# A change to a kernel

A Trainium2 kernel in Tile for eight cores. Each change is traced through the code before it is run; then its result is given, and at the end why.

## The inputs

From the reference program:

~~~python
D_MODEL = 1024
BATCH = 1
SEQ = 512
DEPTH = 2
CTX_LEN = 256
GRID_W = 64
N_MIXERS = 2
N_LAYERS_A = (DEPTH + 1) // 2
N_LAYERS_B = DEPTH // 2
BRANCH_WIDTH = D_MODEL
DA_HEAD_DIM = 64
DA_HEADS = BRANCH_WIDTH // (2 * DA_HEAD_DIM)
DA_QK_WIDTH = DA_HEADS * 2 * DA_HEAD_DIM
DA_IN_WIDTH = 2 * DA_QK_WIDTH + 2 * BRANCH_WIDTH
GQ_HEAD_DIM = 128
GQ_HEADS = BRANCH_WIDTH // GQ_HEAD_DIM
GQ_KV_HEADS = 2
GQ_Q_WIDTH = GQ_HEADS * GQ_HEAD_DIM
GQ_KV_WIDTH = GQ_KV_HEADS * GQ_HEAD_DIM
GQ_IN_WIDTH = GQ_Q_WIDTH + 2 * GQ_KV_WIDTH + BRANCH_WIDTH
ROPE_THETA = 10000.0
Q_BLOCK = 128
NORM_EPS = 1e-6
kernel_name = "hybrid_diffattn_gqa_prefix_backbone"
_drawn_inputs = setup_float32
def setup_float32(seed: int = 0) -> dict:
    key = jax.random.key(0)
    ks = jax.random.split(key, 16)
    f32 = jnp.float32
    D = D_MODEL
    s_in = D ** -0.5
    return {
        "x": jax.random.normal(ks[0], (BATCH, SEQ, D), f32),
        "c": jax.random.normal(ks[1], (BATCH, D), f32),
        "ctx": jax.random.normal(ks[2], (BATCH, CTX_LEN, D), f32),
        "c_ctx": jax.random.normal(ks[3], (D,), f32),
        "ada_w": jax.random.normal(ks[4], (DEPTH, D, 3 * D), f32) * (0.5 * s_in),
        "ada_b": jax.random.normal(ks[5], (DEPTH, 3 * D), f32) * 0.01,
        "pre_g": 1.0 + 0.05 * jax.random.normal(ks[6], (DEPTH, D), f32),
        "post_g": 1.0 + 0.05 * jax.random.normal(ks[7], (DEPTH, D), f32),
        "w_out": jax.random.normal(ks[8], (DEPTH, BRANCH_WIDTH, D), f32) * (BRANCH_WIDTH ** -0.5),
        "a_w_in": jax.random.normal(ks[9], (N_LAYERS_A, D, DA_IN_WIDTH), f32) * s_in,
        "a_lambda": jax.random.normal(ks[10], (N_LAYERS_A, 4, DA_HEAD_DIM), f32) * 0.1,
        "a_subln_g": 1.0 + 0.05 * jax.random.normal(ks[11], (N_LAYERS_A, 2 * DA_HEAD_DIM), f32),
        "b_w_in": jax.random.normal(ks[12], (N_LAYERS_B, D, GQ_IN_WIDTH), f32) * s_in,
        "b_qk_g": 1.0 + 0.05 * jax.random.normal(ks[13], (N_LAYERS_B, 2, GQ_HEAD_DIM), f32),
    }
def setup_float32(seed=0):
    import zlib
    import numpy as np
    out = dict(_drawn_inputs(seed))
    spreads = {}
    factors = {'post_g': 2.771, 'a_subln_g': 3.446, 'b_qk_g': 8.0}
    for name, (base, spread) in spreads.items():
        noise = np.random.default_rng([zlib.crc32(name.encode()), seed]).standard_normal(out[name].shape)
        drawn = base * np.exp(spread * noise) if base else spread * noise
        out[name] = __import__('jax').numpy.asarray(drawn.astype(out[name].dtype))
    for name, factor in factors.items():
        out[name] = (out[name] * factor).astype(out[name].dtype)
    return out
def setup_inputs():
    return {k: jnp.asarray(v).astype(jnp.bfloat16) for k, v in setup_float32(0).items()}
~~~

## The kernel

This version passes the check below.

~~~python
import contextlib
import math
import numpy as np
import concourse.bass as bass
from concourse import mybir
BF = mybir.dt.bfloat16
FP = mybir.dt.float16
F32 = mybir.dt.float32
AF = mybir.ActivationFunctionType
OP = mybir.AluOpType
AX = mybir.AxisListType
EPS = 1e-6
CORES = ("core_a", "core_b", "hbm")
def input_shard_spec():
    return {"ada_w": (None, None, CORES), "x": (None, CORES, None), "ctx": (None, CORES, None)}
def _rot(width):
    half = width // 2
    m = np.zeros((128, 128), np.float32)
    for base in range(0, 128, width):
        for d in range(half):
            m[base + d, base + half + d] = -1.0
            m[base + half + d, base + d] = 1.0
    return m.T
def _tables(head_dim):
    tok = np.arange(512)
    rows, cols = tok // 64, tok % 64
    ad = head_dim // 2
    fr = 10000.0 ** (-np.arange(0, ad, 2, dtype=np.float32) / ad)
    ang = np.concatenate([rows[:, None] * fr, cols[:, None] * fr], -1)
    reps = 128 // ang.shape[1]
    return np.tile(np.cos(ang), (1, reps)).T, np.tile(np.sin(ang), (1, reps)).T
def kernel(tc, ins, outs):
    nc = tc.nc
    out = outs[0]
    V, A, G, PE, SY = nc.vector, nc.scalar, nc.gpsimd, nc.tensor, nc.sync
    groups = [list(range(8))]
    ident_np = np.eye(128, dtype=np.float16)
    cosA, sinA = _tables(64)
    byrow = (np.arange(128) % 32 < 16)[:, None]
    tabA_np = np.concatenate([_rot(64)] + [
        f for t in (cosA, sinA)
        for f in (np.where(byrow, t[:, ::64], 1.0), np.where(byrow, 1.0, t[:, :64]))], 1).astype(np.float16)
    cosB, sinB = _tables(128)
    tabB = np.zeros((8, 128, 192), np.float32)
    for r in range(8):
        tabB[r, :, 0:64] = cosB[:, 64 * r : 64 * r + 64]
        tabB[r, :, 64:96] = 1.0
        tabB[r, :, 96:160] = sinB[:, 64 * r : 64 * r + 64]
    pair_np = (np.arange(128)[:, None] % 64 == np.arange(128)[None, :] % 64).astype(np.float32)
    ident_d = nc.inline_tensor(ident_np, name="ident_d")
    tabA_d = nc.inline_tensor(tabA_np, name="taba_d")
    rotB_d = nc.inline_tensor(_rot(128).astype(np.float16), name="rotb_d")
    tabB_d = nc.inline_tensor(tabB.reshape(1024, 192).astype(np.float16), name="tabb_d")
    pair_d = nc.inline_tensor(pair_np, name="pair_d")
    with tc.sbuf_pool(name="sb", bufs=1) as sb, tc.psum_pool(name="ps", bufs=1) as psp:
        def T(shape, dt, name, **kw):
            return sb.tile(shape, dt, name=name, **kw)
        def PP(shape, dt=F32, name="pp"):
            return psp.tile(shape, dt, name=name, tag="pp", bufs=2)
        def PS(shape, dt=F32, name="pS"):
            return psp.tile(shape, dt, name=name, tag="pS", bufs=2)
        def PO(shape, dt=F32, name="po"):
            return psp.tile(shape, dt, name=name, tag="po", bufs=1)
        def PM(shape, dt=F32, name="pm"):
            return psp.tile(shape, dt, name=name, tag="pm", bufs=1)
        modall0 = T([128, 24, 2], F32, "modall0")
        modall1 = T([128, 24, 2], F32, "modall1")
        oall = T([128, 8, 96], FP, "oall")
        kall = T([128, 8, 192], FP, "kall")
        vall = T([128, 6, 256], FP, "vall")
        hX = [T([128, 4, 512], FP, f"hX{c}", tag=f"hX{c}") for c in range(2)]
        hC = T([128, 8, 256], FP, "hC", tag="hC")
        fin = [T([128, 8, 256], BF, f"fin{h}") for h in range(2)]
        c16 = T([16, 128], BF, "c16")
        ident = T([128, 128], FP, "ident")
        with tc.collective(
            replica_groups=groups,
            shared_outs=[modall0[:], modall1[:], oall[:], kall[:], vall[:], fin[0][:], fin[1][:], hX[0][:], hX[1][:], hC[:]],
            sems=10,
        ) as cc, contextlib.ExitStack() as es:
            es.enter_context(tc.manual_schedule())
            def bc(ap, shape):
                return ap.to_broadcast(shape)
            def exch(k, dst, src, acquire, **pat):
                n = cc.remote_dma_broadcast_einops(dst, src, remote_sem=cc.sems[k], **pat)
                cc.wait_inc(cc.sems[k], n, acquire=[acquire])
            aw = [T([128, 8, 384], BF, f"aw{l}") for l in range(2)]
            vrows = T([83, 128], BF, "vrows")
            lam_in = T([128, 2, 2, 64], BF, "lam_in")
            win = ins["a_w_in"].rearrange("o (k p) c -> p (o k) c", p=128)
            wb = ins["b_w_in"].rearrange("o (k p) c -> p (o k) c", p=128)
            wa = [T([128, 8, 128], BF, f"wa{s}", tag=f"wa{s}") for s in range(4)]
            tabA = T([128, 272], FP, "tabA")
            tabF = T([128, 2, 512], FP, "tabF", tag="t2c")
            xo = T([96, 1024], BF, "xo")
            wo = [T([128, 8, 1024], BF, "wo0"), None]
            wkv = T([128, 8, 512], BF, "wkv")
            rotB = T([128, 128], FP, "rotB")
            tabBs = T([128, 2, 96], FP, "tabBs")
            pairm = T([128, 128], F32, "pairm")
            wq = T([128, 8, 1024], BF, "wq")
            wz = T([128, 8, 1024], BF, "wz")
            identb = T([128, 128], BF, "identb")
            onesw = T([128, 512], BF, "onesw")
            ones = onesw[:, 0:128]
            onesh = T([128, 64], FP, "onesh")
            epsc = T([128, 1], F32, "epsc")
            lnc = T([128, 1], F32, "lnc")
            b40 = T([128, 1], F32, "b40")
            SY.dma_start(out=xo[0:64, :], in_=ins["x"][0])
            A.dma_start(out=c16[8:16, :], in_=ins["c_ctx"].rearrange("(k p) -> k p", p=128))
            SY.dma_start(out=c16[0:8, :], in_=ins["c"].rearrange("o (k p) -> (o k) p", p=128))
            V.memset(ident[:], 0.0)
            aw_src = ins["ada_w"][0].rearrange("(k p) m -> p k m", p=128)
            A.dma_start(out=aw[0][:, 0:4, :], in_=aw_src[:, 0:4, :])
            SY.dma_start(out=aw[0][:, 4:8, :], in_=aw_src[:, 4:8, :])
            A.preload_act_table_set("natural_log_exp_and_others")
            V.memset(onesw[:], 1.0)
            V.memset(epsc[:], EPS)
            V.memset(b40[:], 40.0)
            V.memset(lnc[:], -0.5 * math.log(128.0))
            G.affine_select(out=ident[:], in_=ident[:], compare_op=OP.not_equal, fill=1.0, base=0,
                            pattern=[[-1, 128]], channel_multiplier=1)
            pid = nc.sync.partition_id()
            G.dma_start(out=xo[64:96, :], in_=ins["ctx"][0])
            G.dma_start(out=vrows[0:48, :], in_=ins["ada_b"].rearrange("l (k p) -> (l k) p", p=128))
            G.dma_start(out=vrows[48:64, :], in_=ins["pre_g"].rearrange("l (k p) -> (l k) p", p=128))
            G.dma_start(out=vrows[64:80, :], in_=ins["post_g"].rearrange("l (k p) -> (l k) p", p=128))
            G.dma_start(out=vrows[80:82, :], in_=ins["b_qk_g"].rearrange("o l p -> (o l) p"))
            G.dma_start(out=vrows[82:83, :], in_=ins["a_subln_g"][:, :])
            def load_wa(s):
                SY.dma_start(out=wa[s][:], in_=win[:, :, bass.ds(pid * 128 + s * 1024, 128)])
            load_wa(1)
            SY.dma_start(out=tabA[:], in_=tabA_d[:])
            def warm(n, m):
                p = PO([128, 512], name="warm")
                for _ in range(n):
                    PE.matmul(p[:, 0 : m.shape[-1]], ones, m, start=True, stop=True)
            warm(9, onesw[:])
            sc = T([16, 128], FP, "sc")
            zc = T([16, 128], F32, "zcc")
            ssx = T([96, 1], F32, "ssx")
            rsx = T([96, 1], F32, "rsx")
            dgx = T([96, 96], FP, "dgx")
            junkv = T([96, 1024], BF, "junkv", tag="t2b")
            RX, RC_ = slice(0, 64), slice(64, 96)
            def rs_ln(r):
                A.activation(rsx[r, :], ssx[r, :], AF.Ln, scale=1.0 / 1024, bias=epsc[r, :])
            def rs_exp(r):
                A.activation(rsx[r, :], rsx[r, :], AF.Exp, scale=-0.5)
                V.tensor_scalar(dgx[r, r], ident[r, r], rsx[r, :], None, op0=OP.mult)
            V.scalar_tensor_tensor(junkv[RX, :], xo[RX, :], 1.0, xo[RX, :], op0=OP.mult, op1=OP.mult,
                                   accum_out=ssx[RX, :])
            V.tensor_scalar(zc[:], c16[:], -40.0, None, op0=OP.max)
            rs_ln(RX)
            A.activation(zc[:], zc[:], AF.Exp, scale=-1.0)
            rs_exp(RX)
            A.activation(zc[:], zc[:], AF.Ln, bias=1.0)
            A.activation(zc[:], zc[:], AF.Exp, scale=-1.0)
            ph = [PP([128, 4, 64], name="ph") for _ in range(2)]
            for k in range(8):
                PE.matmul(ph[k // 4][:, k % 4, :], xo[RX, k * 128 : k * 128 + 128], dgx[RX, RX], start=True, stop=True)
            hsx = [T([128, 4, 64], FP, f"hsx{c}") for c in range(2)]
            V.tensor_copy(hsx[0][:], ph[0][:])
            V.tensor_tensor(sc[:], zc[:], c16[:], op=OP.mult)
            pt = PM([128, 16], FP)
            warm(3, onesw[:])
            PE.transpose(pt[:], sc[:], ident[0:16, 0:16])
            scT = T([128, 2, 8], FP, "scT")
            V.tensor_copy(scT[:].rearrange("p a b -> p (a b)"), pt[:])
            V.tensor_copy(hsx[1][:], ph[1][:])
            warm(2, onesw[:])
            A.activation(junkv[RC_, :], xo[RC_, :], AF.Square, accum_out=ssx[RC_, :])
            hsc = T([128, 8, 32], FP, "hsc")
            def ada(l, p):
                for m in range(3):
                    for k in range(8):
                        PE.matmul(p[:, m, :], aw[l][:, k, m * 128 : m * 128 + 128], scT[:, :, k],
                                  start=(k == 0), stop=(k == 7))
            def ada_send(l, dst, p):
                loc = T([128, 3, 2], F32, f"modloc{l}")
                V.tensor_copy(loc[:], p[:])
                exch(l, dst[:].rearrange("p (r m) v -> p r (m v)", r=8), loc[:].rearrange("p m v -> p (m v)"),
                     dst[:], repeat="R p f -> S p R f")
                return loc
            def hx(sem, dst, src):
                exch(sem, dst, src, dst, repeat="R p k t -> S p k R t")
            hx(7, hX[0][:].rearrange("p k (r t) -> p k r t", r=8), hsx[0][:])
            pada0 = PM([128, 3, 2])
            ada(0, pada0)
            warm(3, onesw[:])
            rs_ln(RC_)
            rs_exp(RC_)
            loc0 = ada_send(0, modall0, pada0)
            V.tensor_copy(wa[0][0:1, 0, 0:1], loc0[0:1, 0, 0:1])
            load_wa(0)
            G.memset(onesh[:], 1.0)
            for i, f in enumerate((tabA[:, 128:200], tabA[:, 200:272])):
                G.tensor_tensor(tabF[:, i, :].rearrange("p (r c) -> p r c", r=8), bc(f[:, 0:8].unsqueeze(2), [128, 8, 64]),
                                bc(f[:, 8:72].unsqueeze(1), [128, 8, 64]), op=OP.mult)
                if i == 0:
                    hx(8, hX[1][:].rearrange("p k (r t) -> p k r t", r=8), hsx[1][:])
            V.tensor_copy(identb[:], ident[:])
            pv = PM([128, 83], BF)
            PE.transpose(pv[:], vrows[:], identb[0:83, 0:83])
            vT = T([128, 83], F32, "vT")
            V.tensor_copy(vT[:], pv[:])
            phc = PS([128, 8, 32], name="phc")
            for k in range(8):
                PE.matmul(phc[:, k, :], xo[64:96, k * 128 : k * 128 + 128], dgx[64:96, 64:96], start=True, stop=True)
            A.activation(hsc[:], phc[:], AF.Copy)
            hx(9, hC[:].rearrange("p k (r t) -> p k r t", r=8), hsc[:])
            for w_ in (2, 3):
                G.tensor_copy(wa[w_][0:1, 0, 0:1], hsc[0:1, 0, 0:1])
            load_wa(2)
            load_wa(3)
            G.dma_start(out=lam_in[:].rearrange("p a b c -> p (a b c)"),
                        in_=ins["a_lambda"].rearrange("o a b -> (o a b)").partition_broadcast(128))
            warm(2, onesw[:])
            SY.dma_start(out=aw[1][:], in_=ins["ada_w"][1].rearrange("(k p) m -> p k m", p=128))
            SY.dma_start(out=rotB[:], in_=rotB_d[:])
            SY.dma_start(out=tabBs[:].rearrange("p a b -> p (a b)"), in_=tabB_d[bass.ds(pid * 128, 128), :])
            SY.dma_start(out=pairm[:], in_=pair_d[:])
            SY.dma_start(out=wo[0][:], in_=ins["w_out"][0].rearrange("(k p) d -> p k d", p=128))
            SY.dma_start(out=wkv[:], in_=wb[:, :, 1024:1536])
            SY.dma_start(out=wq[:, 0:4], in_=wb[:, 0:4, 0:1024])
            def mods(l, src):
                m = T([128, 24, 2], F32, f"mod{l}")
                V.tensor_tensor(m[:], src[:], bc(vT[:, 24 * l : 24 * l + 24].unsqueeze(2), [128, 24, 2]), op=OP.add)
                s = T([128, 8, 2], F32, f"scl{l}")
                V.scalar_tensor_tensor(s[:], m[:, 8:16, :], 1.0,
                                       bc(vT[:, 48 + 8 * l : 56 + 8 * l].unsqueeze(2), [128, 8, 2]),
                                       op0=OP.add, op1=OP.mult)
                g = T([128, 8, 2], F32, f"gp{l}")
                G.tensor_tensor(g[:], m[:, 16:24, :], bc(vT[:, 64 + 8 * l : 72 + 8 * l].unsqueeze(2), [128, 8, 2]),
                                op=OP.mult)
                return m, s, g
            def spread(src, name):
                t = T([128, 8, 96], FP, name)
                G.tensor_copy(t[:, :, 0:64], bc(src[:, :, 0:1], [128, 8, 64]))
                G.tensor_copy(t[:, :, 64:96], bc(src[:, :, 1:2], [128, 8, 32]))
                return t
            mod0, scl0, gp0 = mods(0, modall0)
            G0 = spread(gp0, "G0")
            hT = T([128, 8, 768], FP, "hT", tag="big16")
            rotA, cA, sA = tabA[:, 0:128], tabF[:, 0, :], tabF[:, 1, :]
            def modul(k, v):
                src = hX[k // 4][:, k % 4, :] if v == 0 else hC[:, k, :]
                dst = hT[:, k, 0:512] if v == 0 else hT[:, k, 512:768]
                if k % 3 == 2:
                    A.activation(dst, src, AF.Identity, scale=scl0[:, k, v : v + 1], bias=mod0[:, k, v : v + 1])
                else:
                    V.tensor_scalar(dst, src, scl0[:, k, v : v + 1], mod0[:, k, v : v + 1], op0=OP.mult, op1=OP.add)
            def pj(s, lo, hi, p, ks):
                for k in ks:
                    PE.matmul(p[:], wa[s][:, k, :], hT[:, k, lo:hi], start=(k == 0), stop=(k == 7))
            pkx = PP([128, 512], name="pkx")
            pqx = PP([128, 512], name="pqx")
            for k in range(4):
                modul(k, 0)
                pj(1, 0, 512, pkx, (k,))
            for k in range(4, 8):
                modul(k, 0)
                pj(1, 0, 512, pkx, (k,))
            pxo = PS([128, 8, 96], BF, name="pxo")
            for k in range(8):
                PE.transpose(pxo[:, k, :], xo[:, k * 128 : k * 128 + 128], identb[0:96, 0:96])
            xoT = T([128, 8, 96], FP, "xoT")
            A.activation(xoT[:], pxo[:], AF.Copy)
            sqx = T([128, 8, 96], BF, "sqx")
            G.tensor_tensor(sqx[:], xoT[:], xoT[:], op=OP.mult)
            pj(0, 0, 512, pqx, range(8))
            kT = T([128, 768], FP, "kT")
            qT = T([128, 768], FP, "qT")
            def rope_a(dst, p, scl, nm):
                e = T([128, 512], FP, f"qe{nm}")
                A.activation(e[:], p[:], AF.Copy, scale=scl)
                a = T([128, 512], FP, f"qa{nm}")
                V.tensor_tensor(a[:], e[:], cA, op=OP.mult)
                return e, a
            def rope_b(dst, ea, nm):
                e, a = ea
                r = PM([128, 512])
                PE.matmul(r[:], rotA, e[:], start=True, stop=True)
                b = T([128, 512], FP, f"qb{nm}")
                V.tensor_tensor(b[:], r[:], sA, op=OP.mult)
                V.tensor_tensor(dst[:, 0:512], a[:], b[:], op=OP.add)
            for k in range(8):
                modul(k, 1)
            ka_ = rope_a(kT, pkx, 1.0, "k")
            pc = PO([128, 256], name="pkc")
            pj(1, 512, 768, pc, range(8))
            rope_b(kT, ka_, "k")
            qa_ = rope_a(qT, pqx, 0.125, "q")
            A.activation(kT[:, 512:768], pc[:], AF.Copy)
            pc = PS([128, 256], name="pqc")
            pj(0, 512, 768, pc, range(8))
            A.activation(qT[:, 512:768], pc[:], AF.Copy, scale=0.125)
            lpr = T([128, 2, 64], F32, "lpr")
            G.tensor_tensor(lpr[:], lam_in[:, :, 0, :], lam_in[:, :, 1, :], op=OP.mult)
            lsm = T([128, 2], F32, "lsm")
            nlam = T([128, 1], F32, "nlam")
            lam_init = 0.8 - 0.6 * math.exp(0.0)
            gsub = T([128, 1], F32, "gsub")
            def lam():
                V.tensor_reduce(lsm[:], lpr[:], axis=AX.X, op=OP.add)
                A.activation(lsm[:], lsm[:], AF.Exp)
                V.scalar_tensor_tensor(nlam[:], lsm[:, 1:2], -lam_init, lsm[:, 0:1], op0=OP.add, op1=OP.subtract)
                V.tensor_scalar(gsub[:], vT[:, 82:83], 1.0 - lam_init, None, op0=OP.mult)
            gz = T([128, 768], FP, "gz")
            vt = T([128, 6, 128], FP, "vt")
            osend = T([128, 8, 96], FP, "osend")
            prob, sps = {}, {}
            def vproj(t0, nt, p, i0=0):
                for t in range(nt):
                    for k in range(8):
                        PE.matmul(p[:, i0 + t, :], hT[:, k, (t0 + t) * 128 : (t0 + t + 1) * 128], wa[2][:, k, :],
                                  start=(k == 0), stop=(k == 7))
            zv = T([128, 768], FP, "zv")
            zs = [T([128, 512], F32, "zsx", tag="t2a"), T([128, 256], F32, "zsc", tag="t2b")]
            zg = T([128, 768], FP, "zg")
            def zev(p, lo, hi):
                V.tensor_scalar(zv[:, lo:hi], p, -40.0, None, op0=OP.max)
            def zact(lo, hi, part):
                t = zs[0][:, lo:hi] if lo < 512 else zs[1][:]
                if part == 0:
                    A.activation(t, zv[:, lo:hi], AF.Exp, scale=-1.0)
                elif part == 1:
                    A.activation(t, t, AF.Ln, bias=1.0)
                else:
                    A.activation(zg[:, lo:hi], t, AF.Exp, scale=-1.0)
                    G.tensor_tensor(gz[:, lo:hi], zv[:, lo:hi], zg[:, lo:hi], op=OP.mult)
            kc, kx = [4, 5], [0, 1, 2, 3, 4, 5]
            KS = {0: kx, 1: kx, 2: kx, 3: kx, 4: kc, 5: kc}
            mxs = {}
            def S(qt, s):
                nk = len(KS[qt])
                lo = KS[qt][0] * 128
                p = PS([128, nk * 128])
                for c0 in range(0, nk * 128, 512):
                    c1 = min(c0 + 512, nk * 128)
                    PE.matmul(p[:, c0:c1], qT[s * 64 : s * 64 + 64, qt * 128 : qt * 128 + 128],
                              kT[s * 64 : s * 64 + 64, lo + c0 : lo + c1], start=True, stop=True)
                sps[qt, s] = p
            def MX(qt, s):
                mx = T([128, 1], F32, "mx", bufs=8)
                V.tensor_reduce(mx[:], sps[qt, s][:], axis=AX.X, op=OP.max, negate=True)
                mxs[qt, s] = mx
            def EX(qt, s):
                nk = len(KS[qt])
                if qt == 2:
                    e = T([128, 768], FP, f"probx{s}", tag=f"hX{s}")
                else:
                    e = T([128, nk * 128], FP, "prob", bufs=4) if nk == 6 else T([128, 256], FP, "probc", bufs=4)
                dn = T([128, 1], F32, "dn", bufs=8)
                A.activation(e[:, 0 : nk * 128], sps[qt, s][:], AF.Exp, bias=mxs[qt, s][:], accum_out=dn[:])
                prob[qt, s] = (e, dn)
            def RC(qt, s):
                e, dn = prob[qt, s]
                rc = T([128, 1], F32, "rc", bufs=8)
                V.reciprocal(rc[:], dn[:])
                dg = T([128, 128], FP, "dg", bufs=8)
                if s == 0:
                    G.tensor_scalar(dg[:], ident[:], rc[:], None, op0=OP.mult)
                else:
                    G.tensor_scalar(dg[:], ident[:], rc[:], nlam[:], op0=OP.mult, op1=OP.mult)
                prob[qt, s] = (e, dg)
            ats = {}
            def TT(qt, wide=False):
                nk = len(KS[qt])
                at = T([128, 768], FP, "at", bufs=2)
                pcs = []
                pw_ = PS([128, 768], name="patw") if wide else None
                for j0 in range(0, nk, 4):
                    j1 = min(j0 + 4, nk)
                    p = pw_[:, j0 * 128 : j1 * 128] if wide else PP([128, (j1 - j0) * 128], name="pat")[:]
                    for j in range(j0, j1):
                        for s in range(2):
                            e, dg = prob[qt, s]
                            PE.matmul(p[:, (j - j0) * 128 : (j - j0 + 1) * 128], e[:, j * 128 : j * 128 + 128], dg[:],
                                      start=(s == 0), stop=(s == 1))
                    pcs.append((p, j0, j1))
                ats[qt] = (at, pcs)
            def TE(qt, swap=False):
                at, pcs = ats[qt]
                for p, j0, j1 in pcs:
                    if (j0 == 0) != swap:
                        V.tensor_copy(at[:, j0 * 128 : j1 * 128], p)
                    else:
                        A.activation(at[:, j0 * 128 : j1 * 128], p, AF.Copy)
            def PV(qt, po):
                at, _ = ats[qt]
                ks = KS[qt]
                for j in range(len(ks)):
                    PE.matmul(po, vt[:, ks[j], :], at[:, j * 128 : j * 128 + 128], start=(j == 0),
                              stop=(j == len(ks) - 1))
            tl = {}
            def tail_a(qt, n, po):
                sq = T([128, n * 128], BF, "sq0", bufs=2)
                A.activation(sq[:], po[:, 0 : n * 128], AF.Square)
                og = T([128, n * 128], FP, "og", bufs=2)
                V.scalar_tensor_tensor(og[:], po[:, 0 : n * 128], gsub[:], gz[:, qt * 128 : (qt + n) * 128],
                                       op0=OP.mult, op1=OP.mult)
                tl[qt] = sq, og, n
            def tail_b(qt, pool=PM):
                pm = pool([128, tl[qt][2] * 128])
                PE.matmul(pm[:], ones, tl[qt][0][:], start=True, stop=True)
                tl[qt] += (pm,)
            def tail_c(qt, eng):
                _, og, n, pm = tl[qt]
                rs = T([128, n * 128], F32, "rs0", bufs=2)
                A.activation(rs[:], pm[:], AF.Ln, scale=1.0 / 128, bias=epsc[:])
                rh = T([128, n * 128], FP, "rh0", bufs=2)
                A.activation(rh[:], rs[:], AF.Exp, scale=-0.5)
                if qt < 4:
                    dst = osend[:, 2 * qt : 2 * (qt + n), 0:64]
                    m = 2 * n
                else:
                    dst = osend[:, :, 64:96]
                    m = 8
                eng.tensor_tensor(dst, og[:].rearrange("p (a b) -> p a b", a=m),
                                  rh[:].rearrange("p (a b) -> p a b", a=m), op=OP.mult)
            def filler(po, n):
                for _ in range(n):
                    PE.matmul(po[:, 256:512], ones, onesw[:, 0:256], start=True, stop=True)
            def unit(qt, s):
                MX(qt, s)
                EX(qt, s)
            def rope_q():
                e, a = qa_
                r = PM([128, 512])
                PE.matmul(r[:], rotA, e[:], start=True, stop=True)
                return r, a
            rq, qa2 = rope_q()
            zc_p = PP([128, 256], name="pzc")
            pj(3, 512, 768, zc_p, range(0, 4))
            S(4, 0)
            S(4, 1)
            unit(4, 0)
            pj(3, 512, 768, zc_p, range(4, 8))
            zx_p = PP([128, 512], name="pzx")
            pj(3, 0, 256, zx_p[:, 0:256], range(0, 3))
            S(5, 0)
            unit(4, 1)
            S(5, 1)
            qb2 = T([128, 512], FP, "qbq")
            V.tensor_tensor(qb2[:], rq[:], sA, op=OP.mult)
            V.tensor_tensor(qT[:, 0:512], qa2[:], qb2[:], op=OP.add)
            pj(3, 0, 256, zx_p[:, 0:256], range(3, 8))
            unit(5, 0)
            S(0, 0)
            unit(5, 1)
            zev(zc_p[:], 512, 768)
            zact(512, 768, 0)
            zev(zx_p[:, 0:256], 0, 256)
            lam()
            S(0, 1)
            pj(3, 256, 512, zx_p[:, 256:512], range(8))
            zact(0, 256, 0)
            zact(512, 768, 1)
            zact(0, 256, 1)
            unit(0, 0)
            zact(512, 768, 2)
            RC(4, 0)
            RC(4, 1)
            RC(5, 0)
            RC(5, 1)
            pvx = PP([128, 4, 128], name="pvx")
            vproj(0, 2, pvx, 0)
            unit(0, 1)
            zev(zx_p[:, 256:512], 256, 512)
            S(1, 0)
            RC(0, 0)
            vproj(2, 2, pvx, 2)
            unit(1, 0)
            A.activation(vt[:, 0:4, :], pvx[:], AF.Copy)
            S(1, 1)
            RC(0, 1)
            TT(4)
            S(2, 0)
            unit(1, 1)
            pvc = PM([128, 2, 128], name="pvc")
            vproj(4, 2, pvc)
            zact(0, 256, 2)
            unit(2, 0)
            RC(1, 0)
            TE(4)
            S(2, 1)
            TT(5)
            A.activation(vt[:, 4:6, :], pvc[:], AF.Copy)
            TE(5, True)
            RC(1, 1)
            S(3, 0)
            unit(2, 1)
            RC(2, 0)
            TT(0)
            zact(256, 512, 0)
            po45 = PO([128, 512], name="po")
            PV(4, po45[:, 0:128])
            PV(5, po45[:, 128:256])
            unit(3, 0)
            S(3, 1)
            RC(2, 1)
            TE(0)
            pada = PM([128, 3, 2])
            ada(1, pada)
            zact(256, 512, 1)
            unit(3, 1)
            TT(1)
            loc1 = ada_send(1, modall1, pada)
            V.tensor_copy(wq[0:1, 4, 0:1], loc1[0:1, 0, 0:1])
            SY.dma_start(out=wq[:, 4:8], in_=wb[:, 4:8, 0:1024])
            RC(3, 0)
            zact(256, 512, 2)
            TE(1)
            po01 = PS([128, 512], name="po01")
            PV(0, po01[:, 0:128])
            TT(2, True)
            RC(3, 1)
            sxx = T([128, 96], F32, "sxx")
            tail_a(4, 2, po45)
            PV(1, po01[:, 128:256])
            TE(2)
            mod1, scl1, gp1 = mods(1, modall1)
            S1 = spread(scl1, "S1")
            B1 = spread(mod1[:, 0:8, :], "B1")
            xs1 = T([128, 8, 96], FP, "xs1")
            dgg = T([128, 8, 128], FP, "dgg")
            TT(3)
            TE(3)
            tail_b(4)
            tail_a(0, 2, po01)
            V.tensor_tensor(xs1[:], xoT[:], S1[:], op=OP.mult)
            tail_c(4, V)
            po2 = PO([128, 512], name="po")
            PV(2, po2[:, 0:128])
            PV(3, po2[:, 128:256])
            tail_b(0)
            tail_a(2, 2, po2)
            tail_c(0, V)
            psx = PS([128, 96])
            for k in range(8):
                PE.matmul(psx[:], ones, sqx[:, k, :], start=(k == 0), stop=(k == 7))
            tail_b(2, PS)
            pk2 = PP([128, 2, 2, 96], name="pk2")
            pv2 = PP([96, 2, 256], name="pv2")
            k2 = T([128, 2, 2, 96], FP, "k2")
            v2 = T([96, 2, 256], F32, "v2", tag="hC")
            def kproj(p, src):
                for g in range(2):
                    for k in range(8):
                        PE.matmul(p[:, g, :], wkv[:, k, g * 128 : g * 128 + 128], src[:, k, :], start=(k == 0), stop=(k == 7))
            def vproj1(p, src):
                for k in range(8):
                    PE.matmul(p, src[:, k, :], wkv[:, k, 256:512], start=(k == 0), stop=(k == 7))
            kproj(pk2[:, 0], xs1)
            tail_c(2, V)
            V.tensor_copy(sxx[:], psx[:])
            vproj1(pv2[:, 0, :], xs1)
            kproj(pk2[:, 1], B1)
            vproj1(pv2[:, 1, :], B1)
            exch(2, oall[:], osend[:], oall[:], rearrange="R p S t -> S p R t")
            G.tensor_copy(wz[0:1, 0, 0:1], osend[0:1, 7, 63:64])
            SY.dma_start(out=wz[:], in_=wb[:, :, 1536:2560])
            for dt in range(8):
                G.tensor_scalar(dgg[:, dt, :], ident[:], gp1[:, dt, 0:1], None, op0=OP.mult)
            A.activation(k2[:], pk2[:], AF.Copy)
            A.activation(v2[:], pv2[:], AF.Copy)
            def rstd(dst, ssum, n, tmp):
                A.activation(tmp, ssum, AF.Ln, scale=1.0 / n, bias=epsc[0 : ssum.shape[0], :])
                A.activation(dst, tmp, AF.Exp, scale=-0.5)
            tg = T([128, 8, 96], FP, "tg")
            st = T([128, 8, 3, 96], BF, "st", tag="aw0")
            tgs = T([128, 8, 96], FP, "tgs")
            h1 = T([128, 8, 96], FP, "h1")
            DS = (slice(0, 5), slice(5, 8))
            YS = (slice(0, 4), slice(4, 6), slice(6, 8))
            ys = []
            for i, d in enumerate(YS):
                y = (PS, PS, PO)[i]([128, d.stop - d.start, 96], name="py")
                for dt in range(d.start, d.stop):
                    for k in range(8):
                        PE.matmul(y[:, dt - d.start, :], wo[0][:, k, dt * 128 : dt * 128 + 128], oall[:, k, :],
                                  start=(k == 0), stop=(k == 7))
                ys.append(y)
            pmy = PM([128, 96], name="pmy")
            pmx = PP([128, 96], name="pmx")
            pmg = PP([128, 96], name="pmg")
            def accum(p, c, d):
                for k in range(d.start, d.stop):
                    PE.matmul(p[:], ones, st[:, k, c, :], start=(k == 0), stop=(k == 7))
            def y_sq(i):
                A.activation(st[:, YS[i], 0, :], ys[i][:], AF.Square)
            def y_gate(i):
                d = YS[i]
                V.tensor_tensor(tg[:, d, :], ys[i][:], G0[:, d, :], op=OP.mult)
                V.tensor_tensor(st[:, d, 2, :], tg[:, d, :], xoT[:, d, :], op=OP.mult)
            def g_sq(i):
                A.activation(st[:, YS[i], 1, :], tg[:, YS[i], :], AF.Square)
            y_sq(0)
            y_gate(0)
            y_sq(1)
            g_sq(0)
            y_gate(1)
            accum(pmy, 0, YS[0])
            accum(pmy, 0, YS[1])
            accum(pmx, 2, YS[0])
            accum(pmg, 1, YS[0])
            y_sq(2)
            accum(pmy, 0, YS[2])
            y_gate(2)
            g_sq(1)
            g_sq(2)
            accum(pmx, 2, YS[1])
            accum(pmg, 1, YS[1])
            pg = PS([128, 512], name="pg")
            for dt in range(8):
                h = dt // 4
                PE.matmul(pg[h * 64 : h * 64 + 64, (dt % 4) * 128 : (dt % 4 + 1) * 128], onesh[:], dgg[:, dt, :],
                          start=True, stop=True)
            accum(pmx, 2, YS[2])
            accum(pmg, 1, YS[2])
            rt = T([128, 96], F32, "rt")
            ry = T([128, 96], F32, "ry")
            ryh = T([128, 96], FP, "ryh")
            ry2 = T([128, 96], F32, "ry2")
            A.activation(rt[:], pmy[:], AF.Ln, scale=1.0 / 1024, bias=epsc[:])
            A.activation(ry[:], rt[:], AF.Exp, scale=-0.5)
            A.activation(ry2[:], rt[:], AF.Exp, scale=-1.0)
            A.activation(ryh[:], rt[:], AF.Exp, scale=-0.5)
            grow = T([128, 512], F32, "grow", tag="wa0")
            A.activation(grow[:], pg[:], AF.Copy)
            V.tensor_tensor(tgs[:, DS[0], :], tg[:, DS[0], :], S1[:, DS[0], :], op=OP.mult)
            G.tensor_tensor(tgs[:, DS[1], :], tg[:, DS[1], :], S1[:, DS[1], :], op=OP.mult)
            pk = PS([128, 2, 96], name="pk")
            pvv = PS([96, 256], name="pvv")
            kproj(pk, tgs)
            vproj1(pvv[:], tgs)
            ptok = PO([96, 2], name="ptok")
            PE.matmul(ptok[:, 0:1], ryh[0:1, :], onesw[0:1, 0:1], start=True, stop=True)
            u = T([128, 96], F32, "u")
            w = T([128, 96], F32, "w")
            V.scalar_tensor_tensor(w[:], pmx[:], 2.0, ry[:], op0=OP.mult, op1=OP.mult)
            V.tensor_tensor(u[:], pmg[:], ry2[:], op=OP.mult)
            V.tensor_tensor(w[:], w[:], sxx[:], op=OP.add)
            V.tensor_tensor(u[:], u[:], w[:], op=OP.add)
            V.tensor_scalar(u[:], u[:], 0.0, None, op0=OP.max)
            rx = T([128, 96], FP, "rx")
            rstd(rx[:], u[:], 1024, rt[:])
            PE.matmul(ptok[:, 1:2], rx[0:1, :], onesw[0:1, 0:1], start=True, stop=True)
            kf = T([128, 2, 96], FP, "kf")
            OW = slice(0, 64)
            def h1_mul(e, d, a, src):
                e.tensor_tensor(h1[:, d, OW], src[:, d, OW], bc(a[:, OW].unsqueeze(1), [128, d.stop - d.start, 64]), op=OP.mult)
            def h1_add(e, d, b):
                e.tensor_tensor(h1[:, d, OW], h1[:, d, OW], b[:, d, OW], op=OP.add)
            h1_mul(G, DS[1], ryh, tgs)
            h1_add(G, DS[1], xs1)
            V.tensor_tensor(kf[:], pk[:], bc(ry[:].unsqueeze(1), [128, 2, 96]), op=OP.mult)
            V.tensor_tensor(kf[:], kf[:], k2[:, 0], op=OP.add)
            h1_mul(V, DS[0], ryh, tgs)
            V.tensor_tensor(kf[:], kf[:], bc(rx[:].unsqueeze(1), [128, 2, 96]), op=OP.mult)
            V.tensor_tensor(kf[:], kf[:], k2[:, 1], op=OP.add)
            ksq = T([128, 2, 96], BF, "ksq")
            A.activation(ksq[:], kf[:], AF.Square)
            kg = T([128, 2, 96], FP, "kg")
            V.tensor_scalar(kg[:], kf[:], vT[:, 81:82], None, op0=OP.mult)
            h1_mul(G, DS[1], rx, h1)
            h1_add(G, DS[1], B1)
            h1_add(V, DS[0], xs1)
            h1_mul(V, DS[0], rx, h1)
            h1_add(V, DS[0], B1)
            pmk = PM([128, 2, 96])
            PE.matmul(pmk[:], ones, ksq[:], start=True, stop=True)
            pr = PP([128, 2, 96], name="prk")
            PE.matmul(pr[:], rotB[:], kg[:], start=True, stop=True)
            cB, sB = tabBs[:, 0, :], tabBs[:, 1, :]
            krt = T([128, 2, 96], F32, "krt")
            krs = T([128, 2, 96], FP, "krs")
            rstd(krs[:], pmk[:], 128, krt[:])
            ka = T([128, 2, 96], FP, "ka")
            V.tensor_tensor(ka[:], kg[:], bc(cB.unsqueeze(1), [128, 2, 96]), op=OP.mult)
            kb = T([128, 2, 96], FP, "kb")
            V.tensor_tensor(kb[:], pr[:], bc(sB.unsqueeze(1), [128, 2, 96]), op=OP.mult)
            V.tensor_tensor(ka[:], ka[:], kb[:], op=OP.add)
            ko = T([128, 2, 96], FP, "ko")
            V.tensor_tensor(ko[:], ka[:], krs[:], op=OP.mult)
            x1 = T([128, 8, 64], FP, "x1")
            G.tensor_tensor(x1[:], tg[:, :, 0:64], bc(ryh[:, 0:64].unsqueeze(1), [128, 8, 64]), op=OP.mult)
            exch(3, kall[:], ko[:].rearrange("p g t -> p (g t)"), kall[:], repeat="R p f -> S p R f")
            tok = T([96, 2], F32, "tok")
            V.tensor_copy(tok[:], ptok[:])
            vf = T([96, 256], F32, "vf", tag="wa1")
            vo = T([96, 256], FP, "vo")
            V.scalar_tensor_tensor(vf[:], pvv[:], tok[:, 0:1], v2[:, 0, :], op0=OP.mult, op1=OP.add)
            V.scalar_tensor_tensor(vo[:], vf[:], tok[:, 1:2], v2[:, 1, :], op0=OP.mult, op1=OP.add)
            exch(4, vall[:], vo[:], vall[:], repeat="R (j i) c -> S (R i) j c", sizes={"j": 6, "i": 16})
            wo[1] = T([128, 8, 1024], BF, "wo1", tag="big16")
            G.tensor_copy(wo[1][0:1, 0, 0:1], vo[0:1, 0:1])
            SY.dma_start(out=wo[1][:], in_=ins["w_out"][1].rearrange("(k p) d -> p k d", p=128))
            qsq = T([128, 512], BF, "qsq")
            qg = T([128, 8, 64], FP, "qg")
            q1 = T([128, 8, 64], FP, "q1")
            qrs = T([128, 4], F32, "qrs")
            qrt = T([128, 4], F32, "qrt")
            zr = T([128, 8, 64], F32, "zr", tag="wa2")
            zv1 = T([128, 8, 64], FP, "zv1")
            z1 = T([128, 8, 64], F32, "z1", tag="t2a")
            pq, pz = {}, {}
            def hproj(p, w_, a):
                for h in range(4):
                    for k in range(8):
                        PE.matmul(p[:, h, :], w_[:, k, (4 * a + h) * 128 : (4 * a + h + 1) * 128], h1[:, k, OW],
                                  start=(k == 0), stop=(k == 7))
                return p
            def qpost_a(a):
                sl = slice(4 * a, 4 * a + 4)
                A.activation(qg[:, sl, :], pq[a][:], AF.Identity, scale=vT[:, 80:81])
                A.activation(qsq[:, 256 * a : 256 * a + 256].rearrange("p (h t) -> p h t", h=4), pq[a][:], AF.Square)
            def qpost_b(a, pr):
                sl = slice(4 * a, 4 * a + 4)
                PE.matmul(pr[:], rotB[:], qg[:, sl, :], start=True, stop=True)
                G.tensor_tensor(q1[:, sl, :], qg[:, sl, :], bc(cB[:, 0:64].unsqueeze(1), [128, 4, 64]), op=OP.mult)
                qb = T([128, 4, 64], FP, f"qb1{a}")
                V.tensor_tensor(qb[:], pr[:], bc(sB[:, 0:64].unsqueeze(1), [128, 4, 64]), op=OP.mult)
                V.tensor_tensor(q1[:, sl, :], q1[:, sl, :], qb[:], op=OP.add)
            kv5 = kall[:].rearrange("p r (g j i) -> p g j r i", g=2, j=6)
            pt1 = T([128, 6, 512], FP, "pt1", tag="aw1")
            oz1 = T([128, 8, 64], FP, "oz1")
            gz1 = T([128, 8, 64], FP, "gz1")
            def S1_(qt):
                g = qt // 2
                p = PS([128, 2, 512], name="ps1")
                for hf in range(2):
                    PE.matmul(p[:, hf, 0:384], q1[:, 2 * qt : 2 * qt + 2, :],
                              kv5[:, g, 3 * hf : 3 * hf + 3, :, :], start=True, stop=True)
                sps[qt] = p[:, :, 0:384]
            def M1(qt):
                mx = T([128, 1], F32, "mx", bufs=8)
                V.tensor_reduce(mx[:], sps[qt], axis=AX.XY, op=OP.max, negate=True)
                V.tensor_scalar(mx[:], mx[:], qrs[:, qt : qt + 1], None, op0=OP.mult)
                mxs[qt] = mx
            def X1(qt):
                mx = mxs[qt]
                e = T([128, 768], FP, "prob", bufs=4)
                dn = T([128, 1], F32, "dn", bufs=8)
                A.activation(e[:].rearrange("p (a b) -> p a b", a=2), sps[qt], AF.Exp,
                             scale=qrs[:, qt : qt + 1], bias=mx[:], accum_out=dn[:])
                prob[qt] = (e, dn)
            def R1(qt):
                e, dn = prob[qt]
                rc = T([128, 1], F32, "rc", bufs=8)
                V.reciprocal(rc[:], dn[:])
                dg = T([128, 128], FP, "dg", bufs=8)
                V.tensor_scalar(dg[:], ident[:], rc[:], None, op0=OP.mult)
                prob[qt] = (e, dg)
            pws = {}
            def T1(qt, wide=False):
                e, dg = prob[qt]
                pcs = []
                pw_ = PS([128, 6, 128], name="patw1") if wide else None
                for j0 in range(0, 6, 4):
                    j1 = min(j0 + 4, 6)
                    pa = pw_[:, j0:j1, :] if wide else PP([128, j1 - j0, 128], name="pat1")[:]
                    for j in range(j0, j1):
                        PE.matmul(pa[:, j - j0, :], e[:, j * 128 : j * 128 + 128], dg[:], start=True, stop=True)
                    pcs.append(pa)
                ats[qt] = pcs
                pws[qt] = pw_
            def E1a(qt):
                A.activation(pt1[:, 0:4, qt * 128 : qt * 128 + 128], ats[qt][0], AF.Copy)
            def E1b(qt):
                V.tensor_copy(pt1[:, 4:6, qt * 128 : qt * 128 + 128], ats[qt][1])
            pos = {}
            def P1(qt, po):
                g = qt // 2
                for j in range(6):
                    PE.matmul(po[:, 0:128], vall[:, j, g * 128 : g * 128 + 128], pt1[:, j, qt * 128 : qt * 128 + 128],
                              start=(j == 0), stop=(j == 5))
                pos[qt] = po
            def O1v(qt):
                V.tensor_tensor(oz1[:, 2 * qt : 2 * qt + 2, :], pos[qt][:, 0:128].rearrange("p (a b) -> p a b", a=2),
                                gz1[:, 2 * qt : 2 * qt + 2, :], op=OP.mult)
            def z_act(a, part):
                sl = slice(4 * a, 4 * a + 4)
                if part == 0 and a == 0:
                    V.tensor_scalar(zv1[:, sl, :], pz[a][:], -40.0, None, op0=OP.max)
                elif part == 1 and a == 0:
                    A.activation(z1[:, sl, :], zv1[:, sl, :], AF.Exp, scale=-1.0)
                elif part == 0:
                    A.activation(zr[:, sl, :], pz[a][:], AF.Relu, bias=b40[:])
                    G.tensor_scalar(zv1[:, sl, :], zr[:, sl, :], -40.0, None, op0=OP.add)
                elif part == 1:
                    A.activation(z1[:, sl, :], zr[:, sl, :], AF.Exp, scale=-1.0, bias=b40[:])
                elif part == 2:
                    A.activation(z1[:, sl, :], z1[:, sl, :], AF.Ln, bias=1.0)
                else:
                    A.activation(gz1[:, sl, :], z1[:, sl, :], AF.Exp, scale=-1.0)
                    G.tensor_tensor(gz1[:, sl, :], zv1[:, sl, :], gz1[:, sl, :], op=OP.mult)
            pq[0] = hproj(PP([128, 4, 64], name="pq0"), wq, 0)
            qpost_a(0)
            pq[1] = hproj(PP([128, 4, 64], name="pq1"), wq, 1)
            qpost_a(1)
            qpost_b(0, PS([128, 4, 64], name="prq0"))
            pz[0] = hproj(PO([128, 4, 64], name="pz0"), wz, 0)
            G.tensor_tensor(q1[:, 4:8, :], qg[:, 4:8, :], bc(cB[:, 0:64].unsqueeze(1), [128, 4, 64]), op=OP.mult)
            prq1 = PM([128, 4, 64], name="prq1")
            PE.matmul(prq1[:], rotB[:], qg[:, 4:8, :], start=True, stop=True)
            pmq = PS([128, 4], name="pmq")
            for t in range(4):
                PE.matmul(pmq[:, t : t + 1], qsq[:, t * 128 : t * 128 + 128], onesw[:, 0:1], start=True, stop=True)
            A.activation(qrt[:], pmq[:], AF.Ln, scale=1.0 / 128, bias=epsc[:])
            A.activation(qrs[:], qrt[:], AF.Exp, scale=-0.5, bias=lnc[:])
            z_act(0, 0)
            z_act(0, 1)
            z_act(0, 2)
            z_act(0, 3)
            G.tensor_tensor(x1[:], x1[:], xoT[:, :, 0:64], op=OP.add)
            S1_(0)
            pz[1] = hproj(PP([128, 4, 64], name="pz1"), wz, 1)
            M1(0)
            X1(0)
            qb11 = T([128, 4, 64], FP, "qb11")
            V.tensor_tensor(qb11[:], prq1[:], bc(sB[:, 0:64].unsqueeze(1), [128, 4, 64]), op=OP.mult)
            z_act(1, 0)
            S1_(1)
            M1(1)
            X1(1)
            V.tensor_tensor(q1[:, 4:8, :], q1[:, 4:8, :], qb11[:], op=OP.add)
            po0 = PO([128, 512], name="po0")
            filler(po0, 10)
            S1_(2)
            R1(0)
            T1(0)
            z_act(1, 1)
            E1a(0)
            M1(2)
            X1(2)
            S1_(3)
            R1(1)
            M1(3)
            z_act(1, 2)
            X1(3)
            z_act(1, 3)
            filler(po0, 4)
            px = PM([128, 512], name="px")
            for dt in range(8):
                h = dt // 4
                PE.matmul(px[h * 64 : h * 64 + 64, (dt % 4) * 128 : (dt % 4 + 1) * 128], x1[:, dt, :], ident[:],
                          start=True, stop=True)
            filler(po0, 7)
            E1b(0)
            T1(1)
            R1(2)
            P1(0, po0)
            E1a(1)
            E1b(1)
            T1(2, True)
            filler(po0, 2)
            A.activation(pt1[:, :, 256:384], pws[2][:], AF.Copy)
            R1(3)
            O1v(0)
            T1(3, True)
            po1 = PO([128, 512], name="po1")
            P1(1, po1)
            V.tensor_copy(pt1[:, :, 384:512], pws[3][:])
            O1v(1)
            yp = PP([128, 512], name="yp")
            def O1(qt):
                for k in (2 * qt, 2 * qt + 1):
                    for h in range(2):
                        PE.matmul(yp[h * 64 : h * 64 + 64, :], oz1[:, k, :], wo[1][:, k, h * 512 : h * 512 + 512],
                                  start=(k == 0), stop=(k == 7))
            O1(0)
            P1(2, PP([128, 512], name="po2"))
            O1v(2)
            P1(3, PO([128, 512], name="po3"))
            O1v(3)
            O1(1)
            O1(2)
            O1(3)
            x1r = T([128, 512], FP, "x1r", tag="t2c")
            A.activation(x1r[:], px[:], AF.Copy)
            ss = T([128, 1], F32, "ss")
            junk2 = T([128, 512], BF, "junk2")
            A.activation(junk2[:], yp[:], AF.Square, accum_out=ss[:])
            ty = T([128, 512], FP, "ty", tag="t2b")
            V.tensor_tensor(ty[:], yp[:], grow[:], op=OP.mult)
            pm = PO([128, 1])
            PE.matmul(pm[:], pairm[:], ss[:], start=True, stop=True)
            r1 = T([128, 1], F32, "r1")
            r2 = T([128, 1], F32, "r2")
            rstd(r2[:], pm[:], 1024, r1[:])
            fo = []
            for h in range(2):
                f = T([128, 256], BF, f"fo{h}")
                V.scalar_tensor_tensor(f[:], ty[:, h * 256 : h * 256 + 256], r2[:], x1r[:, h * 256 : h * 256 + 256],
                                       op0=OP.mult, op1=OP.add)
                fo.append(f)
            ns = [cc.remote_dma_broadcast_einops(fin[h][:], fo[h][:], remote_sem=cc.sems[5 + h], repeat="R p f -> S p R f")
                  for h in range(2)]
            ov = out[0].rearrange("(r t) (a c f) -> c a t r f", t=64, a=2, c=2)
            for h in range(2):
                cc.wait_inc(cc.sems[5 + h], ns[h], acquire=[fin[h][:]])
                for a in range(2):
                    (SY, A)[a].dma_start(out=ov[h, a], in_=fin[h][a * 64 : a * 64 + 64])
~~~

## The check

Each version is built for the chip and then run in the instruction-level simulator with its race detector on. The run must end, and the outputs must be finite and agree with the reference within bounds. A version can fail by a data race, a semaphore race, a deadlock, NaN or inf, wrong values, a read of memory that it has not written, or a refusal by the build. The simulator fills memory that was never written with NaN and refuses most reads of bytes that still belong to an earlier tile. Tile gives a tile its slot at its first write; tiles of one tag take their slots in the order in which the code first writes them, while other ready work may be reordered; a deadlock over slots is found when the kernel is built.

## Change 1, to the kernel above

~~~diff
--- before.py
+++ after.py
@@ -3,6 +3,7 @@
 import numpy as np
 import concourse.bass as bass
 from concourse import mybir
+from concourse.libnrt import PhysicalAddress, get_dma_mask_from_physical, logical_to_physical_core_id
 BF = mybir.dt.bfloat16
 FP = mybir.dt.float16
 F32 = mybir.dt.float32
@@ -897,8 +898,22 @@
                 V.scalar_tensor_tensor(f[:], ty[:, h * 256 : h * 256 + 256], r2[:], x1r[:, h * 256 : h * 256 + 256],
                                        op0=OP.mult, op1=OP.add)
                 fo.append(f)
-            ns = [cc.remote_dma_broadcast_einops(fin[h][:], fo[h][:], remote_sem=cc.sems[5 + h], repeat="R p f -> S p R f")
-                  for h in range(2)]
+            for arm in tc.SwitchCoreId([mybir.EngineType.Pool], n=256):
+                me = arm.logical % 8
+                phys = [logical_to_physical_core_id(arm.logical - me + r, arm.node_id_4, trn_type="TRN2") for r in range(8)]
+                mask = 0xFFFF
+                for p in phys:
+                    mask &= get_dma_mask_from_physical(phys[me], p)
+                assert bin(mask).count("1") == 8
+                pas = [PhysicalAddress.from_phys(p, node_id=arm.node_id_4) for p in phys]
+                for h in range(2):
+                    sem = cc.sems[5 + h].sem
+                    cc.remote_dma_fused([bass.RemoteDMATransfer(
+                        dma_engine_mask=mask,
+                        src=fo[h][:],
+                        dst=bass.Dst(fin[h][:, me, :], rid=pas[0].rid, pnc=pas[0].pnc, write_sem=sem),
+                        tell=[bass.Dst(rid=pa.rid, pnc=pa.pnc, write_sem=sem) for pa in pas[1:]])])
+            ns = [64, 64]
             ov = out[0].rearrange("(r t) (a c f) -> c a t r f", t=64, a=2, c=2)
             for h in range(2):
                 cc.wait_inc(cc.sems[5 + h], ns[h], acquire=[fin[h][:]])
~~~

### Trace

1. Hunks in the diff's order.
   - Import hunk: adds `PhysicalAddress`, `get_dma_mask_from_physical` and `logical_to_physical_core_id`. No buffer is touched.
   - Send hunk: removes the two `cc.remote_dma_broadcast_einops(fin[h][:], fo[h][:], ...)` calls on `cc.sems[5]` and `cc.sems[6]`. It adds a `tc.SwitchCoreId` over Pool with `n=256`. Each arm issues two `cc.remote_dma_fused` calls, reading `fo[h]` ([128, 256] BF), writing `fin[h][:, me, :]`, and signalling `sem`. `ns` becomes the constant `[64, 64]`.
   - The wait and output loop is textually unchanged: `cc.wait_inc(cc.sems[5 + h], ns[h], acquire=[fin[h][:]])`, then two DMAs per `h` that read `fin[h][a * 64 : a * 64 + 64]`.

2. Names and shapes. `fo` is a list of two [128, 256] BF tiles, and both are appended before the switch. `fin[h]` is [128, 8, 256] BF, so `fin[h][:, me, :]` is [128, 256], matching the source: 512 bytes per partition on each side. `me = arm.logical % 8` lies in 0..7, so the last slice, `me = 7`, covers elements 1792..2047 of a 2048-element row. The slice stays in bounds. SBUF and PSUM allocation do not change, because no tile is added.

3. Does the source get read before it is written? `fo[0]` and `fo[1]` are written by `V.scalar_tensor_tensor(f[:], ...)` above the switch, and the fused transfer names `src=fo[h][:]` as an operand. That operand carries the read-after-write dependence that Tile tracks, so the wait on VectorE is ordinary. It closes on `src=fo[h][:]`.

4. Physical ids by hand. For `arm.logical = 0`, `me = 0` and `phys` runs over logical 0..7. For `arm.logical = 11`, `me = 3`, and `arm.logical - me + r` runs over 8..15. For `arm.logical = 255`, `me = 7` and the run is 248..255. Each group of eight is aligned, in keeping with `groups = [list(range(8))]` for the first group. `phys[me]` is the issuing core and `pas[0]` is always rank 0 of the group.

5. Engine mask and the count. `mask` starts at 0xFFFF and is intersected over eight peers; `assert bin(mask).count("1") == 8` fixes eight engines in each arm. The bodies of the mask functions are not printed, so whether the assert holds rests on unseen lines. With one increment per participating engine per signalled core, one sender adds 8 and eight senders add 64. That meets `ns = [64, 64]` under the one-increment-per-engine reading. The Trainium skill describes each participating SDMA engine posting its own strongly ordered +1 after its data, which agrees. How `remote_dma_fused` itself counts is not shown, and no fault is inferred from that.

6. Who receives increments? Rank 0 receives `write_sem=sem` from the `dst` of all eight senders, its own included: 8 × 8 = 64. Rank r in 1..7 receives one `tell` from each of the eight senders, because `pas[1:]` covers ranks 1..7 for every sender, including a tell to itself. That also makes 64. So no core starves at `wait_inc`, and no hang is visible. `sems[5]` serves only h=0 and `sems[6]` only h=1, while the earlier exchanges use 0, 1, 2, 3, 4, 7, 8 and 9. No foreign increment can fill either wait.

7. Who receives the data? The removed call used `repeat="R p f -> S p R f"`, whose R axis on the right addresses the slot in every receiver; each core's `fin[h]` therefore got all eight slots. The new call has one data destination: `dst=bass.Dst(fin[h][:, me, :], rid=pas[0].rid, pnc=pas[0].pnc, write_sem=sem)`.
   - Sender me=0 writes slot 0 of rank 0's `fin[h]`.
   - Sender me=3 writes slot 3 of rank 0's `fin[h]`.
   - Sender me=7 writes slot 7 of rank 0's `fin[h]`.
   The `tell` entries are `bass.Dst(rid=pa.rid, pnc=pa.pnc, write_sem=sem)` with no access pattern, so they carry a semaphore update and no bytes.

8. Rank 0 in full. Its slots 0..7 are disjoint and all written. Each engine's semaphore write lands after that engine's data, and 64 needs every engine of every sender. Rank 0's output DMAs then read complete data, so rank 0's `out` looks correct.

9. Ranks 1..7: is `fin[h]` written by anything else? A search of the printed lines gives the allocation `fin = [T([128, 8, 256], BF, f"fin{h}") for h in range(2)]`, the `shared_outs` entry, the fused `dst`, the `acquire`, and the output DMAs. No memset, local copy or other exchange writes it. The tile has its own name and no shared tag, so no earlier tile's values stand in for it either. On rank 3, for example, even its own contribution goes to rank 0 and not to its own slot 3.

10. Do ranks 1..7 read it? The final loop has no branch on core id: `for a in range(2): (SY, A)[a].dma_start(out=ov[h, a], in_=fin[h][a * 64 : a * 64 + 64])` runs on all eight cores after the wait. On rank 1 the wait for 64 passes on tells alone, and the SP queue then reads partitions 0..63 of a buffer with no write behind it, while ACT reads 64..127. All 2 × 128 × 2048 elements on seven cores are unwritten. The simulator fills such memory with NaN.

11. Could the other outputs be ignored? `input_shard_spec` names inputs only, and the passing code replicated the result to every core. Whether the comparison takes one core's `out` is not printed. The read itself happens on seven cores regardless, and the check counts a read of memory that the kernel has not written as a fault.

12. Remaining places. Deleting `ns = [... for h in range(2)]` removes no wait, since `wait_inc` stays in the loop. Issue on Pool follows earlier Pool work in queue order, and no PSUM operand is involved. Any ready handshake inside the old broadcast is hidden, but rank 0's `fin[h]` has no earlier reader or writer, so an early arrival would overwrite nothing. This leaves the missing data as the only finding.

13. Weighing. Semaphores balance at 64, shapes agree, and rank 0 is complete. The fault on ranks 1..7 is certain on every schedule: the signal arrives without data and the output DMAs read never-written `fin`. The forecast is a failure by a read of unwritten memory, met before any NaN could reach `out`. The main doubt is a check that looks only at rank 0 and lets a copy of unwritten bytes go by.

Verdict before the run: it reads memory that it has not written, or goes out of bounds (chance of passing: 27 in 100).

### Result

The version read memory that it had not written, or went out of bounds.

~~~text
concourse.bass_interp.WorkerFailure: Worker process crashed during simulation: 3 (exit code 1), 4 (exit code 1), 5 (exit code 1), 6 (exit code 1), 7 (exit code 1), 8 (exit code 1)
Worker 3 raised RuntimeError: Attempt to read data for sbuf tensor fin0_108 (id: 14) accessed memory that's uninitialized
(The other workers' errors are in this exception's `raised`, and on stderr.)
~~~

## Trying a fix

Steps 7, 9 and 10 already found this. The message's `fin0_108` is the h=0 `fin` tile, and worker 3 is one of six listed as crashed. `dst=` names only `pas[0]`; this repair gives the other seven receivers bytes with their counts.

~~~diff
--- before.py
+++ after.py
@@ -909,9 +909,10 @@
                 for h in range(2):
                     sem = cc.sems[5 + h].sem
-                    cc.remote_dma_fused([bass.RemoteDMATransfer(
-                        dma_engine_mask=mask,
-                        src=fo[h][:],
-                        dst=bass.Dst(fin[h][:, me, :], rid=pas[0].rid, pnc=pas[0].pnc, write_sem=sem),
-                        tell=[bass.Dst(rid=pa.rid, pnc=pa.pnc, write_sem=sem) for pa in pas[1:]])])
+                    for pa in pas:
+                        cc.remote_dma_fused([bass.RemoteDMATransfer(
+                            dma_engine_mask=mask,
+                            src=fo[h][:],
+                            dst=bass.Dst(fin[h][:, me, :], rid=pa.rid, pnc=pa.pnc, write_sem=sem),
+                            tell=[])])
             ns = [64, 64]
             ov = out[0].rearrange("(r t) (a c f) -> c a t r f", t=64, a=2, c=2)
~~~

Every core now receives all eight slots of both `fin` tiles, and each transfer carries its own count: 8 engines from each of 8 senders make 64, as `ns` announces. The slots stay disjoint. New risks are an empty `tell`, sixteen sends per arm where there were two, and a data destination that might not add 8 like a tell. None of these is visible in printed lines, so the odds are good but not high. Chance of passing: 70 in 100.

The patched version passed the check.

The pass confirms that all eight slots of `fin` are written and their counts arrive on every core; the patched version was not run on a chip. It cures the fault. It gives up the single data destination with seven tells, but keeps the hand-built mask, the eight engines and 64. The forecast's "None of these is visible in printed lines" is wrong for `tell=[]` and the sixteen sends, which the patch prints.

## Why change 1 failed

The check refuses a read of memory that was never written, and a full count does not stand in for the bytes. As called here, `cc.wait_inc` holds no engine itself: it makes this core's later reads of the buffer in `acquire` wait for the count. Before the change, `repeat="R p f -> S p R f"` pushed bytes and counts together to all eight cores. On a chip, the unrepaired version would store whatever bytes `fin` holds on ranks 1 to 7.

The trace in hindsight. The forecast was right. Steps 7, 9 and 10 decided it, and they hold. Seven cores follow from the code, while the message lists six workers and does not say what became of the others. Step 5 rested on unprinted mask functions: the simulation started, so the build got past the `assert`. The patched version keeps `ns = [64, 64]`, which supports a count of 8 from each sender. Step 11 left open whose `out` is compared; the patched version gives every core the full data, so its pass does not settle that. Step 12's handshake stays unprinted.

To carry over. When a broadcast is replaced by a transfer with one data destination and bare semaphore tells, list for each core who writes the receive buffer, then check whether code common to all cores still reads it after the count arrives.
